# A change to a kernel

A Trainium2 kernel in Tile. Each change is traced through the code before it is run; then its result is given, and at the end why.

## The reference

~~~python
import math
import jax, jax.numpy as jnp
from jax import lax
import numpy as np
D_MODEL = 1024
BATCH = 1
SEQ = 1024
DEPTH = 2
N_MIXERS = 2
N_GLA = (DEPTH + 1) // 2
N_DIFF = DEPTH // 2
GLA_HEADS = 4
GLA_DK = D_MODEL // 2
GLA_DV = D_MODEL
GLA_HK = GLA_DK // GLA_HEADS
GLA_HV = GLA_DV // GLA_HEADS
GLA_GATE_RANK = 16
GLA_TAU = 16.0
GLA_CHUNK = 64
DIFF_HEADS = 8
DIFF_HEAD_DIM = D_MODEL // (2 * DIFF_HEADS)
Q_BLOCK = 128
D_FF = -(-8 * D_MODEL // (3 * 256)) * 256
NORM_EPS = 1e-6
SUBLN_EPS = 1e-5
kernel_name = "hybrid_gla_diffattn_swiglu"
def rmsnorm(x, g, eps=NORM_EPS):
    xf = x.astype(jnp.float32)
    y = xf * lax.rsqrt(jnp.mean(xf * xf, axis=-1, keepdims=True) + eps)
    return (y * g.astype(jnp.float32)).astype(x.dtype)
def gla_mixer(h, w_in, w_gate_a, w_gate_b, b_gate, g_norm, w_out):
    B, S, _ = h.shape
    H, HK, HV, C = GLA_HEADS, GLA_HK, GLA_HV, GLA_CHUNK
    N = S // C
    proj = h @ w_in
    q, k, v, r = jnp.split(proj, [GLA_DK, 2 * GLA_DK, 2 * GLA_DK + GLA_DV], axis=-1)
    gk = jax.nn.log_sigmoid(((h @ w_gate_a) @ w_gate_b + b_gate).astype(jnp.float32)) / GLA_TAU
    def to_chunks(t, d):
        return t.reshape(B, N, C, H, d).transpose(1, 0, 3, 2, 4).astype(jnp.float32)
    qc = to_chunks(q, HK) * (HK ** -0.5)
    kc = to_chunks(k, HK)
    vc = to_chunks(v, HV)
    gc = to_chunks(gk, HK)
    causal = jnp.tril(jnp.ones((C, C), dtype=bool))
    def step(state, inp):
        qi, ki, vi, gi = inp
        b = jnp.cumsum(gi, axis=-2)
        o_inter = jnp.einsum('bhck,bhkv->bhcv', qi * jnp.exp(b), state)
        rel = b[:, :, :, None, :] - b[:, :, None, :, :]
        rel = jnp.where(causal[:, :, None], rel, -jnp.inf)
        attn = jnp.einsum('bhik,bhjk,bhijk->bhij', qi, ki, jnp.exp(rel))
        o = o_inter + jnp.einsum('bhij,bhjv->bhiv', attn, vi)
        b_last = b[:, :, -1:, :]
        new_state = (jnp.exp(b_last[:, :, 0, :, None]) * state
                     + jnp.einsum('bhck,bhcv->bhkv', ki * jnp.exp(b_last - b), vi))
        return new_state, o
    state0 = jnp.zeros((B, H, HK, HV), jnp.float32)
    _, o = lax.scan(step, state0, (qc, kc, vc, gc))
    o = o.transpose(1, 0, 3, 2, 4).reshape(B, S, H, HV)
    o = rmsnorm(o, g_norm).astype(h.dtype)
    o = o.reshape(B, S, GLA_DV) * jax.nn.silu(r)
    return o @ w_out
def diff_mixer(h, w_in, lam_q1, lam_k1, lam_q2, lam_k2, g_norm, w_out, lambda_init):
    B, S, _ = h.shape
    H, d = DIFF_HEADS, DIFF_HEAD_DIM
    proj = h @ w_in
    q, k, v = jnp.split(proj, 3, axis=-1)
    q = q.reshape(B, S, H, 2, d).transpose(0, 2, 3, 1, 4)
    k = k.reshape(B, S, H, 2, d).transpose(0, 2, 3, 1, 4)
    v = v.reshape(B, S, H, 2 * d).transpose(0, 2, 1, 3)
    lam = (jnp.exp(jnp.sum(lam_q1.astype(jnp.float32) * lam_k1.astype(jnp.float32)))
           - jnp.exp(jnp.sum(lam_q2.astype(jnp.float32) * lam_k2.astype(jnp.float32)))
           + lambda_init)
    scale = d ** -0.5
    outs = []
    for blk in range(S // Q_BLOCK):
        q0, kend = blk * Q_BLOCK, (blk + 1) * Q_BLOCK
        qb = q[:, :, :, q0:kend]
        kb = k[:, :, :, :kend]
        vb = v[:, :, :kend]
        s = jnp.einsum('bhcqd,bhckd->bhcqk', qb, kb).astype(jnp.float32) * scale
        qpos = q0 + jnp.arange(Q_BLOCK)
        kpos = jnp.arange(kend)
        s = jnp.where(kpos[None, :] <= qpos[:, None], s, -jnp.inf)
        p = jax.nn.softmax(s, axis=-1)
        a = p[:, :, 0] - lam * p[:, :, 1]
        outs.append(jnp.einsum('bhqk,bhkv->bhqv', a.astype(vb.dtype), vb))
    o = jnp.concatenate(outs, axis=2)
    o = rmsnorm(o, g_norm, SUBLN_EPS) * (1.0 - lambda_init)
    o = o.astype(h.dtype).transpose(0, 2, 1, 3).reshape(B, S, H * 2 * d)
    return o @ w_out
def swiglu(h, w_in, w_out):
    gate, up = jnp.split(h @ w_in, 2, axis=-1)
    return (jax.nn.silu(gate) * up) @ w_out
def setup_inputs(seed: int = 0) -> dict:
    key = jax.random.key(seed)
    ks = jax.random.split(key, 20)
    D = D_MODEL
    def w(k, shape, fan_in):
        return jax.random.normal(k, shape, jnp.float32) * fan_in ** -0.5
    def gain(k, shape):
        return 1.0 + 0.02 * jax.random.normal(k, shape, jnp.float32)
    gla_in_w = 2 * GLA_DK + 2 * GLA_DV
    return {
        "x": jax.random.normal(ks[0], (BATCH, SEQ, D), jnp.float32),
        "gla_w_in": w(ks[1], (N_GLA, D, gla_in_w), D),
        "gla_w_gate_a": w(ks[2], (N_GLA, D, GLA_GATE_RANK), D),
        "gla_w_gate_b": w(ks[3], (N_GLA, GLA_GATE_RANK, GLA_DK), GLA_GATE_RANK),
        "gla_b_gate": 0.1 * jax.random.normal(ks[4], (N_GLA, GLA_DK), jnp.float32),
        "gla_norm": gain(ks[5], (N_GLA, GLA_HV)),
        "gla_w_out": w(ks[6], (N_GLA, GLA_DV, D), GLA_DV),
        "diff_w_in": w(ks[7], (N_DIFF, D, 3 * D), D),
        "diff_lam_q1": 0.1 * jax.random.normal(ks[8], (N_DIFF, DIFF_HEAD_DIM), jnp.float32),
        "diff_lam_k1": 0.1 * jax.random.normal(ks[9], (N_DIFF, DIFF_HEAD_DIM), jnp.float32),
        "diff_lam_q2": 0.1 * jax.random.normal(ks[10], (N_DIFF, DIFF_HEAD_DIM), jnp.float32),
        "diff_lam_k2": 0.1 * jax.random.normal(ks[11], (N_DIFF, DIFF_HEAD_DIM), jnp.float32),
        "diff_norm": gain(ks[12], (N_DIFF, 2 * DIFF_HEAD_DIM)),
        "diff_w_out": w(ks[13], (N_DIFF, D, D), D),
        "norm_mixer": gain(ks[14], (DEPTH, D)),
        "norm_ffn": gain(ks[15], (DEPTH, D)),
        "ffn_w_in": w(ks[16], (DEPTH, D, 2 * D_FF), D),
        "ffn_w_out": w(ks[17], (DEPTH, D_FF, D), D_FF),
        "norm_final": gain(ks[18], (D,)),
    }
def reference(x, gla_w_in, gla_w_gate_a, gla_w_gate_b, gla_b_gate, gla_norm, gla_w_out,
              diff_w_in, diff_lam_q1, diff_lam_k1, diff_lam_q2, diff_lam_k2, diff_norm,
              diff_w_out, norm_mixer, norm_ffn, ffn_w_in, ffn_w_out, norm_final):
    for i in range(DEPTH):
        h = rmsnorm(x, norm_mixer[i])
        j = i // N_MIXERS
        if i % N_MIXERS == 0:
            y = gla_mixer(h, gla_w_in[j], gla_w_gate_a[j], gla_w_gate_b[j], gla_b_gate[j],
                          gla_norm[j], gla_w_out[j])
        else:
            lambda_init = 0.8 - 0.6 * math.exp(-0.3 * i)
            y = diff_mixer(h, diff_w_in[j], diff_lam_q1[j], diff_lam_k1[j], diff_lam_q2[j],
                           diff_lam_k2[j], diff_norm[j], diff_w_out[j], lambda_init)
        x = x + y
        x = x + swiglu(rmsnorm(x, norm_ffn[i]), ffn_w_in[i], ffn_w_out[i])
    return rmsnorm(x, norm_final)
_drawn_inputs = setup_inputs
def setup_inputs(seed=0):
    import zlib
    import numpy as np
    out = dict(_drawn_inputs(seed))
    spreads = {}
    factors = {'gla_norm': 3.797,
     'diff_lam_k1': 8.0,
     'diff_lam_q2': 8.0,
     'diff_norm': 6.419,
     'norm_ffn': 2.761,
     'norm_final': 2.902}
    for name, (base, spread) in spreads.items():
        noise = np.random.default_rng([zlib.crc32(name.encode()), seed]).standard_normal(out[name].shape)
        drawn = base * np.exp(spread * noise) if base else spread * noise
        out[name] = __import__('jax').numpy.asarray(drawn.astype(out[name].dtype))
    for name, factor in factors.items():
        out[name] = (out[name] * factor).astype(out[name].dtype)
    return out
~~~

## The kernel

This version passes the check below. Parts that the changes do not touch are left out, as marked.

~~~python
import math
from contextlib import ExitStack
import concourse.bass as bass
import concourse.tile as tile
from concourse import mybir
from concourse._compat import with_exitstack
F32 = mybir.dt.float32
F32R = mybir.dt.float32r
BF16 = mybir.dt.bfloat16
U8 = mybir.dt.uint8
AF = mybir.ActivationFunctionType
ALU = mybir.AluOpType
AX = mybir.AxisListType
P = 128
S = 1024
D = 1024
KD = D // P
NH = 2
HT = S // NH
GH = 4
CPH = HT // P
DH = 8
DFT = 22
LEVELS = (64, 32, 16, 8, 4, 2, 1)
LAMBDA_INIT = 0.8 - 0.6 * math.exp(-0.3 * 1)
def merge(main, filler):
    if not main:
        return list(filler)
    out, done = [], 0
    n, k = len(main), len(filler)
    for i, f in enumerate(main):
        out.append(f)
        upto = (i + 1) * k // n
        out.extend(filler[done:upto])
        done = upto
    return out
def emit(steps):
    for f in steps:
        f()
@with_exitstack
def trunk_kernel(ctx: ExitStack, tc: tile.TileContext, xT, gin, gv, ga, gb, gout,
                 din, dv, dout, fin, fout, vecs, lamv, outT):
    nc = tc.nc
    mm = nc.tensor.matmul
    const = ctx.enter_context(tc.tile_pool(name="const", bufs=1))
    xpool = ctx.enter_context(tc.tile_pool(name="xpool", bufs=1))
    hpool = ctx.enter_context(tc.tile_pool(name="hpool", bufs=1))
    wpool = ctx.enter_context(tc.tile_pool(name="wpool", bufs=4))
    tmp = ctx.enter_context(tc.tile_pool(name="tmp", bufs=2))
    ident = const.tile([P, P], F32, name="ident")
    identb = const.tile([P, P], BF16, name="identb")
    ones = const.tile([P, P], F32, name="ones")
    cmask = const.tile([P, P], BF16, name="cmask")
    vec = const.tile([P, 48], F32, name="vec")
    neglam = const.tile([P, 1], F32, name="neglam")
    gdiff = const.tile([P, 1], F32, name="gdiff")
    eps6 = const.tile([P, 1], F32, name="eps6")
    eps5 = const.tile([P, 1], F32, name="eps5")
    xt = [[xpool.tile([P, HT], F32, name=f"x{k}_{s}") for s in range(NH)] for k in range(KD)]
    for s in range(NH):
        for k in range(KD):
            nc.sync.dma_start(out=xt[k][s], in_=xT[k * P:(k + 1) * P, s * HT:(s + 1) * HT])
    nc.scalar.dma_start(out=vec, in_=vecs)
    nc.vector.memset(ones, 1.0)
    nc.vector.memset(eps6, 1e-6)
# ... lines 66 to 72 left out
    dots = const.tile([P, 2], F32, name="dots")
    def lam_consts():
        lamb = tmp.tile([P, HT], F32, name="sq", bufs=2)[:, :256].rearrange("p (a b) -> p a b", a=4)
        nc.scalar.dma_start(out=lamb, in_=lamv.partition_broadcast(P))
        pr = tmp.tile([P, HT], F32, name="sq", bufs=2)[:, :128].rearrange("p (a b) -> p a b", a=2)
        for i in range(2):
            nc.vector.tensor_tensor(out=pr[:, i, :], in0=lamb[:, 2 * i, :], in1=lamb[:, 2 * i + 1, :], op=ALU.mult)
        nc.vector.reduce_sum(out=dots, in_=pr, axis=AX.X)
        nc.scalar.activation(out=dots, in_=dots, func=AF.Exp)
        nc.vector.tensor_tensor(out=neglam, in0=dots[:, 1:2], in1=dots[:, 0:1], op=ALU.subtract)
        nc.vector.tensor_scalar(out=neglam, in0=neglam, scalar1=-LAMBDA_INIT, scalar2=None, op0=ALU.add)
        nc.vector.tensor_scalar(out=gdiff, in0=vec[:, 42:43], scalar1=1.0 - LAMBDA_INIT, scalar2=None,
                                op0=ALU.mult)
    def load_w(src, pool=None):
        raw = wpool.tile([P, 1024], F32, name="wraw", bufs=2)
        pool = pool or wpool
        hi = pool.tile([P, 1024], F32R, name="whi")
        lo = pool.tile([P, 1024], F32R, name="wlo")
        nc.sync.dma_start(out=raw, in_=src)
        nc.scalar.copy(out=hi, in_=raw)
        nc.vector.tensor_tensor(out=lo, in0=raw, in1=hi.bitcast(F32), op=ALU.subtract)
        return hi, lo
    def split(hi, lo, src):
        ins = nc.scalar.copy(out=hi, in_=src)
        nc.vector.tensor_tensor(out=lo, in0=src, in1=hi.bitcast(F32), op=ALU.subtract)
        return ins
    def mm3(ps, ahi, alo, bhi, blo, start, stop):
        mm(ps, ahi, bhi, start=start, stop=False)
        mm(ps, ahi, blo, start=False, stop=False)
        mm(ps, alo, bhi, start=False, stop=stop)
    gemm_ps = {}
    def exp_ln_table():
        return tc.keep_in_program_order(nc.scalar.preload_act_table_set("natural_log_exp_and_others"))
    def rstd_of(sqsum, n, eps, pspool, tag):
        ps = pspool.tile([P, HT], F32, name="ps_n", tag=tag)
        mm(ps, ones, sqsum, start=True, stop=True)
        rs = tmp.tile([P, HT], F32, name="rs", bufs=1)
        t = tmp.tile([P, HT], F32, name="sq", bufs=2)
        nc.scalar.activation(out=rs, in_=ps, func=AF.Ln, scale=1.0 / n, bias=eps6 if eps == 1e-6 else eps5)
        nc.scalar.activation(out=rs, in_=rs, func=AF.Exp, scale=-0.5)
        nc.vector.scalar_tensor_tensor(out=t, in0=ps, scalar=n * eps, in1=rs, op0=ALU.add, op1=ALU.mult)
        nc.vector.scalar_tensor_tensor(out=t, in0=t, scalar=-0.5 / n, in1=rs, op0=ALU.mult, op1=ALU.mult)
        nc.vector.scalar_tensor_tensor(out=rs, in0=t, scalar=1.5, in1=rs, op0=ALU.add, op1=ALU.mult)
        return rs
    def rms_stats(s):
        acc = tmp.tile([P, HT], F32, name="sqacc", bufs=1)
        for k in range(KD):
            if k == 0:
                nc.scalar.activation(out=acc, in_=xt[k][s], func=AF.Square)
            else:
                sq = tmp.tile([P, HT], F32, name="sq", bufs=2)
                nc.scalar.activation(out=sq, in_=xt[k][s], func=AF.Square)
                nc.vector.tensor_tensor(out=acc, in0=acc, in1=sq, op=ALU.add)
        return rstd_of(acc, D, 1e-6, gemm_ps["pool"], "psA")
    hh = [[None] * NH for _ in range(KD)]
    hl = [[None] * NH for _ in range(KD)]
    def norm_h(gcol, s):
        rs = rms_stats(s)
        for k in range(KD):
            t = tmp.tile([P, HT], F32, name="sq", bufs=2)
            nc.vector.scalar_tensor_tensor(out=t, in0=xt[k][s], scalar=vec[:, gcol + k:gcol + k + 1],
                                           in1=rs, op0=ALU.mult, op1=ALU.mult)
            hh[k][s] = hpool.tile([P, HT], F32R, name=f"hh{k}_{s}")
            hl[k][s] = hpool.tile([P, HT], F32R, name=f"hl{k}_{s}")
            split(hh[k][s], hl[k][s], t)
    def h_of(s):
        return [hh[k][s] for k in range(KD)], [hl[k][s] for k in range(KD)]
    def proj_half(w, s, ps):
        hi, lo = w
        for k in range(KD):
            mm3(ps, hi[:, k * P:(k + 1) * P], lo[:, k * P:(k + 1) * P], hh[k][s], hl[k][s],
                k == 0, k == KD - 1)
    def proj_group(items, s):
        for k in range(KD):
            for (hi, lo), ps in items:
                mm3(ps, hi[:, k * P:(k + 1) * P], lo[:, k * P:(k + 1) * P], hh[k][s], hl[k][s],
                    k == 0, k == KD - 1)
    def out_half(wts, acts, s, m, pool=None):
        pool = pool or gemm_ps["pool"]
        ps = pool.tile([P, HT], F32, name="psA")
        n = len(wts)
        for i, ((hi, lo), (ah, al)) in enumerate(zip(wts, acts)):
            mm3(ps, hi[:, m * P:(m + 1) * P], lo[:, m * P:(m + 1) * P], ah, al, i == 0, i == n - 1)
        nc.vector.tensor_tensor(out=xt[m][s], in0=xt[m][s], in1=ps, op=ALU.add)
    with ExitStack() as pc:
        gp = pc.enter_context(tc.tile_pool(name="gp", bufs=1))
        psA = pc.enter_context(tc.tile_pool(name="psA", bufs=3, space=bass.MemoryType.PSUM))
        psB = pc.enter_context(tc.tile_pool(name="psB", bufs=5, space=bass.MemoryType.PSUM))
        gemm_ps["pool"] = psA
        with tc.issue_after(nc.scalar.preload_act_table_set("natural_log_exp_and_others").ins):
            norm_h(0, 0)
        spare = {"s": None, "i": 0}
        def work():
            if spare["s"] is None:
                return gp.tile([P, HT], F32, name="u", bufs=5)
            i = spare["i"] = (spare["i"] + 1) % 22
            if i >= 16:
                return gp.tile([P, HT], F32, name="u", bufs=5)
            return hpool.tile([P, HT], F32, name="u", tag=f"h{'hl'[i % 2]}{i // 2}_{spare['s']}")
        gbt = gp.tile([P, 512], F32, name="gbt")
        nc.scalar.dma_start(out=gbt, in_=gb)
        attn = [gp.tile([P, HT], F32, name=f"attn{i}") for i in range(2)]
        g1 = [gp.tile([P, HT], F32, name=f"g1_{s}") for s in range(NH)]
        umat = gp.tile([P, P], F32, name="umat")
        masks = {}
        tl = {}
        def gate1(s):
            w = load_w(ga)
            ps = psA.tile([P, HT], F32, name="psA")
            proj_half(w, s, ps)
            nc.vector.tensor_copy(out=g1[s], in_=ps)
            nc.vector.memset(g1[s][32:33, :], 1.0)
        def build_masks():
# ... lines 186 to 190 left out
            for m in LEVELS + (0,):
# ... lines 192 to 194 left out
                mk = gp.tile([P, n], U8, name=f"mask{m}")
# ... lines 196 to 206 left out
        def qk_out(which, u, ps):
            t = gp.tile([P, HT], F32, name=which, bufs=2)
            if which == "q":
                nc.scalar.mul(t, ps, 128 ** -0.5)
            else:
                nc.scalar.copy(out=t, in_=ps)
            tl[which, u] = t
        def norm_late():
            with tc.issue_after(tl["done", GH - 2].ins):
                norm_h(0, 1)
        def qkv_steps(u):
            s, h = divmod(u, GH)
            steps = []
            def qk(which, idx):
                w = load_w(gin[idx])
                ps = psA.tile([P, HT], F32, name="psA")
                proj_half(w, s, ps)
                qk_out(which, u, ps)
            def vstep(t, c):
                if t == 0:
                    c["w"] = [load_w(gv[h, i]) for i in range(2)]
                if t % 2 == 0:
                    c["ps"] = psA.tile([P, HT], F32, name="psA")
                    tl["v", u, t // 2] = gp.tile([P, 2, 256], F32, name=f"v{t // 2}", bufs=2)
# ... lines 231 to 248 left out
        def r_steps(u):
            s, h = divmod(u, GH)
            def rstep(vt):
                w = load_w(gin[8 + 2 * h + vt])
                ps = psA.tile([P, HT], F32, name="psA")
                proj_half(w, s, ps)
                t = gp.tile([P, HT], F32, name=f"sr{vt}")
                nc.scalar.copy(out=t, in_=ps)
                tl["r", u, vt] = t
            return [lambda vt=vt: rstep(vt) for vt in range(2)]
        def unit_steps(u):
# ... lines 260 to 263 left out
            def gate():
                zp = psB.tile([P, HT], F32, name="psB")
# ... lines 266 to 274 left out
                bp = psB.tile([P, HT], F32, name="psB")
                for t in range(CPH):
                    mm(bp[:, t * P:(t + 1) * P], gk[:, t * P:(t + 1) * P], umat, start=True, stop=True)
                tl["b", u] = gp.tile([P, HT], F32, name="b", bufs=2)
                nc.scalar.copy(out=tl["b", u], in_=bp)
            tl["gate", u] = gate
            def level(m):
# ... lines 282 to 286 left out
                L = work()
                Lv = v4(L)
                ps = psB.tile([P, HT], F32, name="psB")
# ... lines 290 to 305 left out
            def diag():
                q, k = tl["q", u], tl["k", u]
                ps = psB.tile([P, HT], F32, name="psB")
                for t in range(CPH):
                    sl = slice(t * P, (t + 1) * P)
                    mm(ps[:, sl], k[:, sl], q[:, sl], start=True, stop=True)
                nc.vector.copy_predicated(out=at, mask=masks[0], data=ps)
            def kdec():
# ... lines 314 to 321 left out
                tp = psB.tile([P, HT], F32, name="psB")
# ... lines 323 to 326 left out
            def qdec():
                eb = work()
                nc.scalar.activation(out=eb, in_=tl["b", u], func=AF.Exp)
                c["last"] = gp.tile([P, CPH], F32, name="last", bufs=2)
                nc.vector.tensor_copy(out=c["last"], in_=eb.rearrange("p (c t) -> p c t", t=P)[:, :, P - 1])
                nc.vector.tensor_tensor(out=eb, in0=eb, in1=tl["q", u], op=ALU.mult)
                c["qe"] = eb
            def state():
                kdT, last = c["kdT"], c["last"]
                for t in range(c["n"]):
                    if t % 2 == 0:
                        kv = psB.tile([P, HT], F32, name="psB")
# ... lines 339 to 341 left out
                    if t == CPH - 1:
                        st = gp.tile([P, 256], F32, name=f"sth{h}")
                    else:
                        st = gp.tile([P, 256], F32, name="st", bufs=3)
# ... lines 346 to 351 left out
            def outp(vt):
                ps = psB.tile([P, HT], F32, name="psB")
                vs = slice(vt * P, (vt + 1) * P)
                for t in range(CPH):
                    cc = s * CPH + t
                    sl = slice(t * P, (t + 1) * P)
                    mm(ps[:, sl], tl["v", u, t // 2][:, t % 2, vs], at[:, sl], start=True, stop=cc == 0)
                    if cc > 0:
                        mm(ps[:, sl], tl["s", h, cc][:, vs], c["qe"][:, sl], start=False, stop=True)
                o = work()
                nc.scalar.copy(out=o, in_=ps)
                c["o", vt] = o
            def norm():
                for vt in range(2):
                    nc.scalar.activation(out=tl["r", u, vt], in_=tl["r", u, vt], func=AF.Silu)
                with tc.issue_after(exp_ln_table().ins):
                    norm2()
            def norm2():
                acc = tmp.tile([P, HT], F32, name="sqacc", bufs=1)
                sq = tmp.tile([P, HT], F32, name="sq", bufs=2)
# ... lines 372 to 375 left out
                for vt in range(2):
# ... lines 377 to 380 left out
                    oh = gp.tile([P, HT], F32R, name=f"oh{vt}", bufs=1)
                    ol = gp.tile([P, HT], F32R, name=f"ol{vt}", bufs=1)
# ... lines 383 to 397 left out
        def out_steps(u):
            s, h = divmod(u, GH)
            c = {}
            def one(m):
                if m == 0:
                    c["w"] = [load_w(gout[(2 * h + i) * P:(2 * h + i + 1) * P, :]) for i in range(2)]
                out_half(c["w"], [tl["on", u, vt] for vt in range(2)], s, m)
            return [lambda m=m: one(m) for m in range(KD)]
        w0 = [load_w(ga), load_w(gin[0]), load_w(gin[4])]
        pss = [psA.tile([P, HT], F32, name="psA") for _ in range(3)]
        proj_group(list(zip(w0, pss)), 0)
        nc.vector.tensor_copy(out=g1[0], in_=pss[0])
        nc.vector.memset(g1[0][32:33, :], 1.0)
# ... lines 411 to 415 left out
        NU = NH * GH
        units = [unit_steps(0)]
        tl["gate", 0]()
        for u in range(NU):
            fill = r_steps(u)
# ... lines 421 to 424 left out
            spare["s"] = {0: 1, 1: 1, 2: 1, 4: 0, 5: 0, 6: 0}.get(u)
            st = units[u]
            if u + 1 < NU:
                units.append(unit_steps(u + 1))
                if u + 1 == GH:
                    fill.append(tl["gate", u + 1])
                else:
                    st = st[:7] + [tl["gate", u + 1]] + st[7:]
            emit(merge(st, fill))
            if u == NU - 2:
                with tc.issue_after(tl["done", u].ins):
                    norm_h(16, 0)
        emit(out_steps(NU - 1))
    def swiglu(layer, gcol, next_norm, first=0, post=None):
        with ExitStack() as pc:
            fp = pc.enter_context(tc.tile_pool(name=f"fp{layer}", bufs=2, reuse_waits="tile"))
            psF = pc.enter_context(tc.tile_pool(name=f"psF{layer}", bufs=5, space=bass.MemoryType.PSUM,
                                                reuse_waits="tile"))
            psA = pc.enter_context(tc.tile_pool(name=f"psA{layer}", bufs=3, space=bass.MemoryType.PSUM,
                                                reuse_waits="tile"))
            gemm_ps["pool"] = psA
            acts = {}
            wts = {}
            def load_in(f):
                wts[f] = (load_w(fin[layer, f]), load_w(fin[layer, DFT + f]))
            def inp(f, s):
                wg, wu = wts[f]
                pg = psA.tile([P, HT], F32, name="psA")
                proj_half(wg, s, pg)
                pu = psA.tile([P, HT], F32, name="psA")
                proj_half(wu, s, pu)
                sg = fp.tile([P, HT], F32, name="sg")
                nc.scalar.activation(out=sg, in_=pg, func=AF.Silu)
                nc.vector.tensor_tensor(out=sg, in0=sg, in1=pu, op=ALU.mult)
                ah = fp.tile([P, HT], F32R, name="ah", bufs=8)
                al = fp.tile([P, HT], F32R, name="al", bufs=8)
                split(ah, al, sg)
                acts[f, s] = (ah, al)
            def load_out(fs, pool):
                return [load_w(fout[layer, f * P:(f + 1) * P, :], pool) for f in fs]
            def outp(w, fs, s):
                for m in range(KD):
                    out_half(w, [acts[f, s] for f in fs], s, m, psF)
            load_in(0)
            load_in(1)
            inp(0, first)
            inp(1, first)
            norm_h(gcol, 1 - first)
            inp(0, 1 - first)
            inp(1, 1 - first)
            NC = DFT // 2
            for c in range(1, NC):
                for f in (2 * c, 2 * c + 1):
                    load_in(f)
                    inp(f, 0)
                    inp(f, 1)
                if c < NC - 1:
                    w = load_out((2 * c - 2, 2 * c - 1), fp)
                    outp(w, (2 * c - 2, 2 * c - 1), 0)
                    outp(w, (2 * c - 2, 2 * c - 1), 1)
            pre = exp_ln_table()
            fa, fb = (2 * NC - 4, 2 * NC - 3), (2 * NC - 2, 2 * NC - 1)
            wa = load_out(fa, fp)
            wb = load_out(fb, None)
            outp(wa, fa, 0)
            outp(wb, fb, 0)
            with tc.issue_after(pre.ins):
                next_norm()
            outp(wa, fa, 1)
            outp(wb, fb, 1)
            if post is not None:
                post()
    swiglu(0, 16, lambda: norm_h(8, 0))
    with ExitStack() as pc:
        ap = pc.enter_context(tc.tile_pool(name="ap", bufs=1, reuse_waits="tile"))
        psS = pc.enter_context(tc.tile_pool(name="psS", bufs=2, space=bass.MemoryType.PSUM, reuse_waits="tile"))
        psC = pc.enter_context(tc.tile_pool(name="psC", bufs=1, space=bass.MemoryType.PSUM, reuse_waits="tile"))
        psA = pc.enter_context(tc.tile_pool(name="psD", bufs=2, space=bass.MemoryType.PSUM, reuse_waits="tile"))
        gemm_ps["pool"] = psA
        ql = [[ap.tile([P, HT], F32R, name=f"ql{i}_{m}") for m in range(2)] for i in range(2)]
        for i in range(2):
# ... lines 506 to 509 left out
        def dproj_steps(n):
            cq, ck, cv = {}, {}, {}
            def qstep(s):
                if "w" not in cq:
                    cq["w"] = load_w(din[n])
                ps = psA.tile([P, HT], F32, name="psA")
                proj_half(cq["w"], s, ps)
                for m in range(2):
                    src = ps[64 * m:64 * m + 64, :]
                    hi = ap.tile([P, HT], F32R, name=f"qh{m}", bufs=2)
                    nc.scalar.copy(out=hi[0:64, :], in_=src)
                    nc.scalar.copy(out=hi[64:128, :], in_=src)
                    nc.vector.tensor_tensor(out=ql[s][m][0:64, :], in0=src, in1=hi[0:64, :].bitcast(F32),
                                            op=ALU.subtract)
                    tl["q", n, s, m] = (hi, ql[s][m])
            def kstep(s):
                if "w" not in ck:
                    ck["w"] = load_w(din[DH + n])
                ps = psA.tile([P, HT], F32, name="psA")
                proj_half(ck["w"], s, ps)
                for m in range(2):
                    src = ps[64 * m:64 * m + 64, :]
                    kk = ap.tile([P, HT], F32R, name=f"kk{m}", bufs=3)
                    nc.scalar.copy(out=kk[0:64, :], in_=src)
                    nc.vector.tensor_tensor(out=kk[64:128, :], in0=src, in1=kk[0:64, :].bitcast(F32),
                                            op=ALU.subtract)
                    tl["k", n, s, m] = kk
            def vstep(t):
                if t == 0:
                    cv["w"] = [load_w(dv[n // 2, i]) for i in range(2)]
                    tl["v", n // 2] = ap.tile([P, 8, 256], F32, name="vd", bufs=1)
                if t % 2 == 0:
                    cv["ps"] = psA.tile([P, HT], F32, name="psA")
# ... lines 543 to 552 left out
            Q = [lambda s=s: qstep(s) for s in range(NH)]
            K = [lambda s=s: kstep(s) for s in range(NH)]
            V = [lambda t=t: vstep(t) for t in range(8)] if n % 2 == 0 else []
            return Q, K, V
        def att_steps(n, s):
            v = n % 2
            c = {}
            def scores(i):
                W = (i + 1) * P
                o = (i % CPH) * P
                sums = []
                for m in range(2):
                    qh, qlo = tl["q", n, s, m]
                    sp = psS.tile([P, S], F32, name="sp")
# ... lines 567 to 575 left out
                    mx = ap.tile([P, 1], F32, name="mx", bufs=4)
                    nc.vector.reduce_max(out=mx, in_=sp[:, :W], axis=AX.X)
                    nc.vector.tensor_scalar(out=mx, in0=mx, scalar1=-scale, scalar2=None, op0=ALU.mult)
                    p = ap.tile([P, S], F32, name=f"p{m}", bufs=2 - m)
                    sm = ap.tile([P, 1], F32, name="sm", bufs=6)
# ... lines 581 to 591 left out
            def values(i):
                o = (i % CPH) * P
                p0 = c["p", i, 0]
                aT = ap.tile([P, S], F32, name="aT", bufs=1)
                for b0 in range(0, i + 1, 4):
                    nb = min(4, i + 1 - b0)
                    tp = psC.tile([P, HT], F32, name="psC")
# ... lines 599 to 601 left out
                if o == 0:
                    c["op"] = psC.tile([P, HT], F32, name="psO")
# ... lines 604 to 606 left out
            def dnorm():
                o = tmp.tile([P, HT], F32, name="sqacc", bufs=1)
                nc.scalar.copy(out=o, in_=c["op"])
                sq = tmp.tile([P, HT], F32, name="sq", bufs=2)
                nc.scalar.activation(out=sq, in_=o, func=AF.Square)
                rs = rstd_of(sq, 128, 1e-5, psC, "psC")
                nc.vector.scalar_tensor_tensor(out=o, in0=o, scalar=gdiff, in1=rs, op0=ALU.mult, op1=ALU.mult)
                oh = ap.tile([P, HT], F32R, name="doh", bufs=2)
                ol = ap.tile([P, HT], F32R, name="dol", bufs=2)
                split(oh, ol, o)
                tl["on", n, s] = (oh, ol)
# ... lines 618 to 625 left out
        def dout_steps(n, s):
            c = wout.setdefault(n, {})
            def one(m):
                if "w" not in c:
                    c["w"] = [load_w(dout[n * P:(n + 1) * P, :])]
                out_half(c["w"], [tl["on", n, s]], s, m)
            return [lambda m=m: one(m) for m in range(KD)]
        wout = {}
        proj = [dproj_steps(n) for n in range(DH)]
        Q, K, V = proj[0]
        emit([Q[0], K[0]] + V[:4])
        norm_h(8, 1)
        for n in range(DH - 1):
            Q, K, V = proj[n]
            dprev = dout_steps(n - 1, 1) if n > 0 else []
            if n > 0 and V:
                emit([Q[1], K[1]] + V[:4])
                emit(merge(att_steps(n, 0), merge(dprev, V[4:])))
            else:
                emit(merge(att_steps(n, 0), [Q[1], K[1]] + merge(dprev, V[4:])))
            Q, K, V = proj[n + 1]
# ... lines 647 to 650 left out
        emit(dout_steps(n, 1))
        norm_h(24, 1)
        emit(att_steps(n, 0))
        emit(dout_steps(n, 0))
    def final(s):
        rs = rms_stats(s)
        for k in range(KD):
            nc.vector.scalar_tensor_tensor(out=xt[k][s], in0=xt[k][s], scalar=vec[:, 32 + k:33 + k], in1=rs,
                                           op0=ALU.mult, op1=ALU.mult)
            nc.sync.dma_start(out=outT[k * P:(k + 1) * P, s * HT:(s + 1) * HT], in_=xt[k][s])
    swiglu(1, 24, lambda: final(0), first=1, post=lambda: final(1))
def _layout(i):
    import numpy as np
    f = lambda a: np.ascontiguousarray(np.asarray(a))
    def mtiles(w):
        k, m = w.shape
        return f(w.reshape(k // P, P, m // P, P).transpose(2, 1, 0, 3).reshape(m // P, P, (k // P) * P))
    def vtiles(w):
        k, m = w.shape
        return f(w.reshape(2, 4, P, m // 256, 256).transpose(3, 0, 2, 1, 4).reshape(m // 256, 2, P, 1024))
    a = {n: np.asarray(v) for n, v in i.items()}
    gw, dw = a["gla_w_in"][0], a["diff_w_in"][0]
    out = {}
    out["xT"] = f(a["x"][0].T)
    out["gin"] = mtiles(np.concatenate([gw[:, :1024], gw[:, 2048:]], axis=1))
    out["gv"] = vtiles(gw[:, 1024:2048])
    out["ga"] = mtiles(np.pad(a["gla_w_gate_a"][0], ((0, 0), (0, 112))))[0]
    gb = np.zeros((P, 512), np.float32)
    gb[:16] = a["gla_w_gate_b"][0]
    gb[32] = a["gla_b_gate"][0]
    out["gb"] = gb
    out["gout"] = f(a["gla_w_out"][0])
    out["din"] = mtiles(dw[:, :2048])
    out["dv"] = vtiles(dw[:, 2048:])
    out["dout"] = f(a["diff_w_out"][0])
    out["fin"] = f(np.stack([mtiles(a["ffn_w_in"][l]) for l in range(2)]))
    out["fout"] = f(a["ffn_w_out"])
    col = lambda v: v.reshape(-1, P).T
    vecs = np.zeros((P, 48), np.float32)
    for j, v in enumerate((a["norm_mixer"][0], a["norm_mixer"][1], a["norm_ffn"][0], a["norm_ffn"][1],
                           a["norm_final"])):
        vecs[:, 8 * j:8 * j + 8] = col(v)
    vecs[:, 40:42] = col(a["gla_norm"][0])
    vecs[:, 42:43] = col(a["diff_norm"][0])
    out["vecs"] = vecs
    out["lamv"] = f(np.stack([a[n][0] for n in ("diff_lam_q1", "diff_lam_k1", "diff_lam_q2", "diff_lam_k2")]))
    return out
_ORDER = ["xT", "gin", "gv", "ga", "gb", "gout", "din", "dv", "dout", "fin", "fout", "vecs", "lamv"]
def kernel(**inputs):
# ... lines 700 to 707 left out
    for name in _ORDER:
        a = lay[name]
        arrays[f"in_{name}"] = a
        args.append(nc.dram_tensor(f"in_{name}", a.shape, _mybir.dt.from_np(a.dtype), kind="ExternalInput").ap())
    args.append(nc.dram_tensor("out_0", (D, S), _mybir.dt.float32, kind="ExternalOutput").ap())
# ... lines 713 to 717 left out
~~~

## The check

Each version is built for the chip and then run in the instruction-level simulator with its race detector on. The run must end, and the outputs must be finite and agree with the reference within bounds. A version can fail by a data race, a semaphore race, a deadlock, NaN or inf, wrong values, a read of memory that it has not written, or a refusal by the build. The simulator fills memory that was never written with NaN and refuses most reads of bytes that still belong to an earlier tile. Tile gives a tile its slot at its first write; tiles of one tag take their slots in the order in which the code first writes them, while other ready work may be reordered; a deadlock over slots is found when the kernel is built. The race detector takes semaphore waits and drains, with what follows from them, as order. Queue order serves between TensorE's matmuls and transposes, except in the row-tile case below; on another engine it does not order a compute instruction's write after an earlier compute instruction's read, whatever the distance. It also counts as data races, when nothing orders them, two engines on one PSUM bank and 32-partition quadrant, reads included; two matmuls from different row tiles of one tiling mode into one bank and quadrant; and two Pool instructions in which different Q7 cores both read or both write the same 16 partitions, the cores being counted from each operand's start partition. A wait on an engine's compute instruction covers its earlier compute instructions. Most reads of SBUF or PSUM bytes last written under another tensor's name are refused, padding included.

## Change 1, to the kernel above

~~~diff
--- before.py
+++ after.py
@@ -21,6 +21,7 @@
 CPH = HT // P
 DH = 8
 DFT = 22
+KS = 3
 LEVELS = (64, 32, 16, 8, 4, 2, 1)
 LAMBDA_INIT = 0.8 - 0.6 * math.exp(-0.3 * 1)
 def merge(main, filler):
@@ -45,7 +46,6 @@
     const = ctx.enter_context(tc.tile_pool(name="const", bufs=1))
     xpool = ctx.enter_context(tc.tile_pool(name="xpool", bufs=1))
     hpool = ctx.enter_context(tc.tile_pool(name="hpool", bufs=1))
-    wpool = ctx.enter_context(tc.tile_pool(name="wpool", bufs=4))
     tmp = ctx.enter_context(tc.tile_pool(name="tmp", bufs=2))
     ident = const.tile([P, P], F32, name="ident")
     identb = const.tile([P, P], BF16, name="identb")
@@ -83,11 +83,11 @@
         nc.vector.tensor_scalar(out=neglam, in0=neglam, scalar1=-LAMBDA_INIT, scalar2=None, op0=ALU.add)
         nc.vector.tensor_scalar(out=gdiff, in0=vec[:, 42:43], scalar1=1.0 - LAMBDA_INIT, scalar2=None,
                                 op0=ALU.mult)
-    def load_w(src, pool=None):
-        raw = wpool.tile([P, 1024], F32, name="wraw", bufs=2)
-        pool = pool or wpool
-        hi = pool.tile([P, 1024], F32R, name="whi")
-        lo = pool.tile([P, 1024], F32R, name="wlo")
+    wp = {}
+    def load_w(src):
+        raw = wp["pool"].tile([P, 1024], F32, name="wraw", bufs=2)
+        hi = wp["pool"].tile([P, 1024], F32R, name="whi")
+        lo = wp["pool"].tile([P, 1024], F32R, name="wlo")
         nc.sync.dma_start(out=raw, in_=src)
         nc.scalar.copy(out=hi, in_=raw)
         nc.vector.tensor_tensor(out=lo, in0=raw, in1=hi.bitcast(F32), op=ALU.subtract)
@@ -155,6 +155,7 @@
             mm3(ps, hi[:, m * P:(m + 1) * P], lo[:, m * P:(m + 1) * P], ah, al, i == 0, i == n - 1)
         nc.vector.tensor_tensor(out=xt[m][s], in0=xt[m][s], in1=ps, op=ALU.add)
     with ExitStack() as pc:
+        wp["pool"] = pc.enter_context(tc.tile_pool(name="wpool0", bufs=4))
         gp = pc.enter_context(tc.tile_pool(name="gp", bufs=1))
         psA = pc.enter_context(tc.tile_pool(name="psA", bufs=3, space=bass.MemoryType.PSUM))
         psB = pc.enter_context(tc.tile_pool(name="psB", bufs=5, space=bass.MemoryType.PSUM))
@@ -436,66 +437,253 @@
                     norm_h(16, 0)
         emit(out_steps(NU - 1))
     def swiglu(layer, gcol, next_norm, first=0, post=None):
+        a, b = first, 1 - first
+        JS = range(KS)
+        KP = range(2 * KS, KD)
         with ExitStack() as pc:
-            fp = pc.enter_context(tc.tile_pool(name=f"fp{layer}", bufs=2, reuse_waits="tile"))
-            psF = pc.enter_context(tc.tile_pool(name=f"psF{layer}", bufs=5, space=bass.MemoryType.PSUM,
+            fp = pc.enter_context(tc.tile_pool(name=f"fp{layer}", bufs=1, reuse_waits="tile"))
+            psP = pc.enter_context(tc.tile_pool(name=f"psP{layer}", bufs=6, space=bass.MemoryType.PSUM,
                                                 reuse_waits="tile"))
-            psA = pc.enter_context(tc.tile_pool(name=f"psA{layer}", bufs=3, space=bass.MemoryType.PSUM,
+            psF = pc.enter_context(tc.tile_pool(name=f"psF{layer}", bufs=2, space=bass.MemoryType.PSUM,
                                                 reuse_waits="tile"))
-            gemm_ps["pool"] = psA
-            acts = {}
-            wts = {}
-            def load_in(f):
-                wts[f] = (load_w(fin[layer, f]), load_w(fin[layer, DFT + f]))
-            def inp(f, s):
-                wg, wu = wts[f]
-                pg = psA.tile([P, HT], F32, name="psA")
-                proj_half(wg, s, pg)
-                pu = psA.tile([P, HT], F32, name="psA")
-                proj_half(wu, s, pu)
-                sg = fp.tile([P, HT], F32, name="sg")
-                nc.scalar.activation(out=sg, in_=pg, func=AF.Silu)
-                nc.vector.tensor_tensor(out=sg, in0=sg, in1=pu, op=ALU.mult)
-                ah = fp.tile([P, HT], F32R, name="ah", bufs=8)
-                al = fp.tile([P, HT], F32R, name="al", bufs=8)
-                split(ah, al, sg)
+            gemm_ps["pool"] = psF
+            acts, W, st = {}, {}, {}
+            W1 = 2 * KS * P
+            def bank():
+                return psP.tile([P, HT], F32, name="psP")
+            def ftile(name, shape=HT, dt=F32, bufs=1):
+                return fp.tile([P, shape], dt, name=name, bufs=bufs)
+            def blocks(hi, lo, n, o=0):
+                return [(hi[:, o + j * P:o + (j + 1) * P], lo[:, o + j * P:o + (j + 1) * P]) for j in range(n)]
+            def prep_gate(f, early=False):
+                w = W[f] = {}
+                raw = w["raw_g"] = ftile("wraw", 1024, bufs=2)
+                nc.sync.dma_start(out=raw, in_=fin[layer, f])
+                if early:
+                    g = []
+                    for i in range(2):
+                        hi, lo = ftile("woh", dt=F32R, bufs=2), ftile("wol", dt=F32R, bufs=2)
+                        split(hi, lo, raw[:, i * 512:(i + 1) * 512])
+                        g += blocks(hi, lo, 4)
+                else:
+                    hi, lo = ftile("gh", 1024, F32R), ftile("gl", 1024, F32R)
+                    split(hi, lo, raw)
+                    g = blocks(hi, lo, KD)
+                w["A11"], w["A12"], w["Ag"] = g[:KS], g[KS:2 * KS], g[2 * KS:]
+            def prep_up(f):
+                w = W[f]
+                rg = w["raw_g"]
+                ru = ftile("wraw", 1024, bufs=2)
+                nc.sync.dma_start(out=ru, in_=fin[layer, DFT + f])
+                n = KS * P
+                tt = nc.vector.tensor_tensor
+                uh, ul = ftile("uh", 1024 - n, F32R), ftile("ul", 1024 - n, F32R)
+                split(uh, ul, ru[:, n:])
+                u = blocks(uh, ul, KD - KS)
+                w["A22"], w["Au"] = u[:KS], u[KS:]
+                tt(out=rg[:, :n], in0=rg[:, :n], in1=ru[:, :n], op=ALU.subtract)
+                tt(out=ru[:, :n], in0=ru[:, :n], in1=ru[:, n:2 * n], op=ALU.add)
+                tt(out=ru[:, n:2 * n], in0=ru[:, n:2 * n], in1=rg[:, :n], op=ALU.subtract)
+                s12h, s12l = ftile("s12h", 2 * n, F32R), ftile("s12l", 2 * n, F32R)
+                split(s12h, s12l, ru[:, :2 * n])
+                tt(out=rg[:, n:2 * n], in0=rg[:, n:2 * n], in1=ru[:, n:2 * n], op=ALU.subtract)
+                s34h, s34l = ftile("s34h", 2 * n, F32R), ftile("s34l", 2 * n, F32R)
+                split(s34h, s34l, rg[:, :2 * n])
+                w["S1"], w["S2"] = blocks(s12h, s12l, KS), blocks(s12h, s12l, KS, n)
+                w["S3"], w["S4"] = blocks(s34h, s34l, KS), blocks(s34h, s34l, KS, n)
+            def prod(ps, terms, cont=False):
+                n = len(terms)
+                for i, ((ah, al), (bh, bl)) in enumerate(terms):
+                    s = i == 0 and not cont
+                    mm(ps, ah, bh, start=s, stop=False, skip_group_check=cont)
+                    mm(ps, ah, bl, start=False, stop=False, skip_group_check=cont)
+                    mm(ps, al, bh, start=False, stop=i == n - 1, skip_group_check=cont)
+            B = {}
+            def plain(s):
+                return [(hh[k][s], hl[k][s]) for k in KP]
+            def pairs(f, wn, bn):
+                return list(zip(W[f][wn], B[bn]))
+            tt = nc.vector.tensor_tensor
+            def t_p1(f, early):
+                return ftile("ah", bufs=4) if early else tmp.tile([P, HT], F32, name="rs", bufs=1)
+            def first_part(f, early=False):
+                d = st[f] = {}
+                d["A"] = bank()
+                prod(d["A"], pairs(f, "A11", "B11"))
+                d["p1"] = t_p1(f, early)
+                nc.scalar.copy(out=d["p1"], in_=d["A"])
+            def p2(f):
+                d = st[f]
+                prod(d["A"], pairs(f, "A12", "B21") + list(zip(W[f]["Ag"], plain(a))), cont=True)
+                d["sg"] = ftile("sg")
+                nc.scalar.activation(out=d["sg"], in_=d["A"], func=AF.Silu)
+            def p6(f):
+                d = st[f]
+                d["B"] = bank()
+                prod(d["B"], pairs(f, "S2", "T2"))
+                d["u2"] = tmp.tile([P, HT], F32, name="sq", bufs=2)
+                tt(out=d["u2"], in0=d["p1"], in1=d["B"], op=ALU.add)
+            def p5(f):
+                d = st[f]
+                d["C"] = bank()
+                prod(d["C"], pairs(f, "S1", "T1"))
+                d["p5"] = tmp.tile([P, HT], F32, name="sqacc", bufs=1)
+                nc.scalar.copy(out=d["p5"], in_=d["C"])
+            def plain_up_b(f):
+                d = st[f]
+                if len(KP):
+                    d["H"] = bank()
+                    prod(d["H"], list(zip(W[f]["Au"], plain(b))))
+            def p7(f):
+                d = st[f]
+                prod(d["B"], pairs(f, "S3", "T3"), cont=True)
+                d["u3"] = tmp.tile([P, HT], F32, name="sq", bufs=2)
+                tt(out=d["u3"], in0=d["p1"], in1=d["B"], op=ALU.add)
+            def p3(f, early=False):
+                d = st[f]
+                terms = pairs(f, "S4", "B22") + list(zip(W[f]["Ag"], plain(b)))
+                if early:
+                    d["G"] = bank()
+                    prod(d["G"], terms)
+                else:
+                    prod(d["C"], terms, cont=True)
+            def p3_out(f):
+                d = st[f]
+                if "G" in d:
+                    tt(out=d["u2"], in0=d["u2"], in1=d["p5"], op=ALU.add)
+                    tt(out=d["u2"], in0=d["u2"], in1=d["G"], op=ALU.add)
+                else:
+                    tt(out=d["u2"], in0=d["u2"], in1=d["C"], op=ALU.add)
+                nc.scalar.activation(out=d["u2"], in_=d["u2"], func=AF.Silu)
+                if "H" in d:
+                    tt(out=d["p5"], in0=d["p5"], in1=d["H"], op=ALU.add)
+            def p4(f):
+                d = st[f]
+                prod(d["B"], pairs(f, "A22", "T4") + list(zip(W[f]["Au"], plain(a))), cont=True)
+                tt(out=d["p1"], in0=d["p1"], in1=d["B"], op=ALU.add)
+                finish(f, a, d["p1"], d["sg"])
+                tt(out=d["u3"], in0=d["u3"], in1=d["p5"], op=ALU.add)
+                finish(f, b, d["u3"], d["u2"])
+            def finish(f, s, up, gate):
+                tt(out=up, in0=up, in1=gate, op=ALU.mult)
+                ah, al = act_tiles(f, s)
+                split(ah, al, up)
                 acts[f, s] = (ah, al)
-            def load_out(fs, pool):
-                return [load_w(fout[layer, f * P:(f + 1) * P, :], pool) for f in fs]
-            def outp(w, fs, s):
-                for m in range(KD):
-                    out_half(w, [acts[f, s] for f in fs], s, m, psF)
-            load_in(0)
-            load_in(1)
-            inp(0, first)
-            inp(1, first)
-            norm_h(gcol, 1 - first)
-            inp(0, 1 - first)
-            inp(1, 1 - first)
+            def act_tiles(f, s):
+                if f >= DFT - 2 and s == b:
+                    i = f - (DFT - 2)
+                    return [hpool.tile([P, HT], F32R, name=f"h{c}{i}_{b}") for c in "hl"]
+                return ftile("ah", dt=F32R, bufs=4), ftile("al", dt=F32R, bufs=4)
+            def load_out(f, mh, tiles=None):
+                raw = ftile("woraw", bufs=2)
+                nc.sync.dma_start(out=raw, in_=fout[layer, f * P:(f + 1) * P, mh * HT:(mh + 1) * HT])
+                if tiles is None:
+                    tiles = ftile("woh", dt=F32R, bufs=2), ftile("wol", dt=F32R, bufs=2)
+                split(*tiles, raw)
+                return tiles
+            def outp(w, fs, s, mh):
+                for i in range(4):
+                    m = 4 * mh + i
+                    ps = psF.tile([P, HT], F32, name="psA")
+                    for j, (hi, lo) in enumerate(w):
+                        mm3(ps, hi[:, i * P:(i + 1) * P], lo[:, i * P:(i + 1) * P], *acts[fs[j], s],
+                            j == 0, j == len(w) - 1)
+                    tt(out=xt[m][s], in0=xt[m][s], in1=ps, op=ALU.add)
+            def out_chunk(fs, ss):
+                for mh in range(2):
+                    w = [load_out(f, mh) for f in fs]
+                    for s in ss:
+                        outp(w, fs, s, mh)
+            def t_tiles(n, j):
+                if n == 1:
+                    return [hpool.tile([P, HT], F32R, name=f"h{c}{j}_{b}") for c in "hl"]
+                return [ftile(f"t{n}{c}{j}", dt=F32R) for c in "hl"]
+            def whole(t, k):
+                tt(out=t, in0=hh[k][a].bitcast(F32), in1=hl[k][a].bitcast(F32), op=ALU.add)
+                return t
+            def normed(k, rs, t):
+                nc.vector.scalar_tensor_tensor(out=t, in0=xt[k][b], scalar=vec[:, gcol + k:gcol + k + 1],
+                                               in1=rs, op0=ALU.mult, op1=ALU.mult)
+                return t
+            def keep(k, t):
+                hh[k][b] = hpool.tile([P, HT], F32R, name=f"hh{k}_{b}")
+                hl[k][b] = hpool.tile([P, HT], F32R, name=f"hl{k}_{b}")
+                split(hh[k][b], hl[k][b], t)
+            def norm_b():
+                c["d11"] = [whole(ftile(f"t4h{j}"), j) for j in JS]
+                c["d21"] = [whole(ftile(f"t3l{j}"), KS + j) for j in JS]
+                rs = c["rs"] = rms_stats(b)
+                for k in KP:
+                    keep(k, normed(k, rs, tmp.tile([P, HT], F32, name="sq", bufs=2)))
+                c["t22"] = []
+                for j in JS:
+                    t = normed(KS + j, rs, ftile("al", bufs=4))
+                    keep(KS + j, t)
+                    c["t22"].append(t)
+                B["B22"] = [(hh[KS + j][b], hl[KS + j][b]) for j in JS]
+            def combos():
+                t1, t2, t4 = c["d11"], c["t22"], c["d21"]
+                t3 = [ftile("ah" if j > 3 - KS else "al", bufs=4) for j in JS]
+                for j in JS:
+                    normed(j, c["rs"], t3[j])
+                    tt(out=t1[j], in0=t3[j], in1=t1[j], op=ALU.subtract)
+                    tt(out=t3[j], in0=t2[j], in1=t3[j], op=ALU.subtract)
+                    tt(out=t2[j], in0=t2[j], in1=t1[j], op=ALU.subtract)
+                    tt(out=t4[j], in0=t4[j], in1=t2[j], op=ALU.subtract)
+                for n, t in ((2, t2), (1, t1), (4, t4), (3, t3)):
+                    B[f"T{n}"] = [t_tiles(n, j) for j in JS]
+                    for j in JS:
+                        split(*B[f"T{n}"][j], t[j])
+            c = {}
+            B["B11"] = [(hh[j][a], hl[j][a]) for j in JS]
+            B["B21"] = [(hh[KS + j][a], hl[KS + j][a]) for j in JS]
+            prep_gate(0)
+            first_part(0, True)
+            p2(0)
+            prep_up(0)
+            prep_gate(1, True)
+            first_part(1, True)
+            p2(1)
+            norm_b()
+            plain_up_b(0)
+            p3(0, True)
+            combos()
+            p6(0)
+            p5(0)
+            p7(0)
+            p3_out(0)
+            p4(0)
             NC = DFT // 2
-            for c in range(1, NC):
-                for f in (2 * c, 2 * c + 1):
-                    load_in(f)
-                    inp(f, 0)
-                    inp(f, 1)
-                if c < NC - 1:
-                    w = load_out((2 * c - 2, 2 * c - 1), fp)
-                    outp(w, (2 * c - 2, 2 * c - 1), 0)
-                    outp(w, (2 * c - 2, 2 * c - 1), 1)
-            pre = exp_ln_table()
-            fa, fb = (2 * NC - 4, 2 * NC - 3), (2 * NC - 2, 2 * NC - 1)
-            wa = load_out(fa, fp)
-            wb = load_out(fb, None)
-            outp(wa, fa, 0)
-            outp(wb, fb, 0)
-            with tc.issue_after(pre.ins):
+            for i in range(NC):
+                for f in (2 * i, 2 * i + 1):
+                    if f == 0:
+                        continue
+                    if f > 1:
+                        prep_gate(f)
+                    prep_up(f)
+                    if f > 1:
+                        first_part(f)
+                    p6(f)
+                    p5(f)
+                    plain_up_b(f)
+                    if f > 1:
+                        p2(f)
+                    p7(f)
+                    p3(f)
+                    p3_out(f)
+                    p4(f)
+                out_chunk((2 * i, 2 * i + 1), (a, b) if i < NC - 2 else (a,))
+            with tc.issue_after(exp_ln_table().ins):
                 next_norm()
-            outp(wa, fa, 1)
-            outp(wb, fb, 1)
+            fs = tuple(range(DFT - 4, DFT))
+            slots = [[(2, 0), (2, 1), (2, 2), (3, 0)], [(3, 1), (3, 2), (4, 0), (4, 1)]]
+            for mh in range(2):
+                outp([load_out(f, mh, t_tiles(*slots[mh][i])) for i, f in enumerate(fs)], fs, b, mh)
             if post is not None:
                 post()
     swiglu(0, 16, lambda: norm_h(8, 0))
     with ExitStack() as pc:
+        wp["pool"] = pc.enter_context(tc.tile_pool(name="wpool1", bufs=4, reuse_waits="tile"))
         ap = pc.enter_context(tc.tile_pool(name="ap", bufs=1, reuse_waits="tile"))
         psS = pc.enter_context(tc.tile_pool(name="psS", bufs=2, space=bass.MemoryType.PSUM, reuse_waits="tile"))
         psC = pc.enter_context(tc.tile_pool(name="psC", bufs=1, space=bass.MemoryType.PSUM, reuse_waits="tile"))
@@ -658,7 +846,7 @@
             nc.vector.scalar_tensor_tensor(out=xt[k][s], in0=xt[k][s], scalar=vec[:, 32 + k:33 + k], in1=rs,
                                            op0=ALU.mult, op1=ALU.mult)
             nc.sync.dma_start(out=outT[k * P:(k + 1) * P, s * HT:(s + 1) * HT], in_=xt[k][s])
-    swiglu(1, 24, lambda: final(0), first=1, post=lambda: final(1))
+    swiglu(1, 24, lambda: final(1), first=1, post=lambda: final(0))
 def _layout(i):
     import numpy as np
     f = lambda a: np.ascontiguousarray(np.asarray(a))
~~~

### Trace

1. Hunks in order.
- `KS = 3`: split size for the feed-forward contraction.
- The global `wpool` goes. `load_w` takes `wp["pool"]`, which is `wpool0` in the GLA scope and `wpool1` in the attention scope.
- `swiglu` is rewritten: pools `fp` (bufs 1), `psP` (6 banks) and `psF` (2 banks). A seven-product scheme covers contraction blocks 0-5, and blocks 6 and 7 (`KP`) are plain. `tmp` tags `rs`, `sq`, `sqacc` and hpool tags `h{h,l}{0..2}_b` get second uses.
- The last call swaps to `final(1)` as `next_norm` and `final(0)` as `post`.

2. Does any `load_w` run without an open pool? The printed calls sit in the GLA and attention scopes, and `swiglu` no longer calls it. Lines 231-248, 647-650 and similar are hidden; no printed caller outside the old `load_out` passes a second argument. Closed on the printed lines.

3. Is the algebra right? With n=384, `rg[:n]` = A11-A21 = S3 and `ru[:n]` = A21+A22 = S1. `ru[n:2n]` = A22-S3 = A21+A22-A11 = S2, and `rg[n:2n]` = A12-S2 = S4. `uh, ul` are split from `ru[:, n:]` before that region is overwritten, 640 columns, so 3 blocks for `A22` and 2 for `Au`.
On the other side, `t1` = B12-B11, `t3` = B22-B12, `t2` = B22-T1, `t4` = B21-T2, which is the usual T4 negated and is therefore added.
Outputs: gate a is P1+P2+`Ag`·a. Gate b is P1+P6+P5+P3+`Ag`·b. Up a is P1+P6+P7+P4+`Au`·a. Up b is `u3`+`p5` with `H` added into `p5`. All four match.

4. Do the continued accumulations hold? `first_part` starts bank A with `start=True`; `p2` goes on with `start=False`. The Trainium skill's PSUM page says a matmul without `first_mm` adds where the bit is set, and that `last_mm` has no effect, so P2 adds to P1. Each bank is a separate `psP` tile, so no other group clears its bits. The copies between (`p1`, `u2`, `u3`, `p5`) read the same tile, and Tile orders the next matmul after that read. Bank C, with P5 then P3, behaves alike. Closed.

5. Is there room? `fp` in KiB: wraw 8, gh/gl 8, uh/ul 5, s12 6, s34 6, woh/wol 8, ah/al 16, sg 2, woraw 4, T2-T4 36: 99 KiB, or 101376 bytes. Standing pools: xpool 32768, hpool 65536, tmp 8192, const about 1900. The sum is about 209770 against about 212,800. As a second measure, the attention scope holds 40 KiB of weights plus ql 8, qh 8, kk 12, vd 8, p 12, aT 4, doh/dol 8: at least 100 KiB over the same base, more than `fp`. PSUM is 6+2 = 8 banks. Fits.

6. The start of `swiglu`: does a slot cycle arise? `sg` has one buffer. `sg(0)` is read in `p4(0)`, yet `p2(1)` writes `sg(1)` earlier in the code. That Silu must wait for `finish(0, a, ...)`. Does `p4(0)` need anything held by it? Bank A1 stays occupied. The banks first written up to `p4(0)` are A0, A1, H0, G0, B0, C0: exactly six, so none waits for A1. The products for f=0 use gh, uh, s12, s34 of f=0, and `woh` of f=1 is not wanted by f=0. The blocked Silu is passed by other ready ScalarE work; the pinned table preload, with the norm issued after it, is outside this stretch. No cycle.

7. Tag `ah`, four slots: p1(0), p1(1), t3[1], t3[2] (`j > 0`). The fifth, act(0,a), needs a t3 slot, freed when T3 is split in `combos`. Act(0,b) takes the other. Act(1,a) takes p1(0)'s slot after `finish(0,a)`, and act(1,b) takes p1(1)'s after `finish(1,a)`. Tag `al`: three `t22` and t3[0], all freed by the T2 and T3 splits. Then act(2,a) waits for `out_chunk((0,1))`, which precedes it.

8. Staging tiles: `d11` lies in `t4h{j}` and `d21` in `t3l{j}`. The split order is T2, T1, T4, T3. T1 consumes `d11` before T4 writes `t4h`; T4 consumes `d21` before T3 writes `t3l`. Source and target are never one slot. `rs` from `norm_b` is last read in `combos`; `p1(2)`, its next holder, comes after. Early `p1` deliberately uses `ah`.

9. hpool: blocks 0-2 of half b are not kept, so tags `hh0_b`..`hl2_b` hold T1, while blocks 3-7 go through `keep`. The readers of half b are `B22` (3-5) and `KP` (6, 7). No read reaches a stale `hh[0..2][b]`.

10. The end: `act_tiles(20, b)` takes `hh0_b`, still owned by T1[0], which `p5(21)` reads later in the code. Does `p5(21)` need that split? It needs s12(21), whose old tile is free after p5(20), a wraw pair freed by `prep_up(20)`, the gh/gl and uh/ul slots freed by the products of `p3(20)` and `p4(20)`, and a bank. Order A20,B20,C20,H20,A21,B21,C21: C21 takes A20's slot, free after the Silu of `p2(20)`. `p5`'s `sqacc` is free once `u3 += p5` and is only for the copy anyway. p1(21) waits for `finish(20,a)`, which writes `ah`, a slot freed by `out_chunk` of 18/19 on half a. u2(21) takes u2(20)'s slot after the multiply, which precedes the blocked split; u3(20) stays held, and only u3(21) in `p7(21)` wants it. So `p5(21)` proceeds and releases T1. No cycle.

11. Last chunk: half b of 18..21 uses `ah/al` for 18, 19 and hpool for 20, 21. Weights enter T2, T3, T4 tiles, all distinct over `slots`, after their last products. Half b's chunks up to i=8 were done in `out_chunk`, so features 0-17 plus 18-21 are each added once; half a has all eleven chunks. `next_norm` works on half a, complete by then: `norm_h(8, 0)` with a=0, `final(1)` with a=1. `post` comes after half b. Correct pairing.

12. Operands: each added `tt` has at most one PSUM input and all start at partition 0. The matmul operands are F32R tiles from `split`. The names `c`, `a`, `b` are not clobbered, since comprehension variables are local. `skip_group_check` is taken as a builder keyword. No GpSimd or narrow PSUM write is added.

13. Precision: the sums enlarge operands by a small factor and every product still uses hi·hi, hi·lo, lo·hi, so the error grows modestly from a near-fp32 base. The bound is not printed; this is a slight risk only.

14. Weighing: no fault found. The riskiest access is the write of act(20,b) into T1's slot, closed by `p5(21)` needing `S1`, T1 and a bank freed by `p2(20)`, and nothing that waits for that write. Residual doubt is scheduling around slots and tolerance. The forecast is a pass.

Verdict before the run: it passes the check (chance of passing: 80 in 100).

### Result

The version passed the check.

## Why change 1 passed

A near version gave wrong values:

~~~text
output 0 (1, 1024, 1024): relative error 1.759e-01 (under 2e-2 is asked for); farthest at (0, 406, 643): 0.06911157071590424 for -4.065275192260742
~~~

From that version to this one:

~~~diff
--- before.py
+++ after.py
@@ -847,5 +847,5 @@
                                            op0=ALU.mult, op1=ALU.mult)
             nc.sync.dma_start(out=outT[k * P:(k + 1) * P, s * HT:(s + 1) * HT], in_=xt[k][s])
-    swiglu(1, 24, lambda: final(0), first=1, post=lambda: final(1))
+    swiglu(1, 24, lambda: final(1), first=1, post=lambda: final(0))
 def _layout(i):
     import numpy as np
~~~

The place most easily broken is the order of the two halves at the end of `swiglu`. The new code takes `a, b = first, 1 - first`, and `out_chunk(..., (a, b) if i < NC - 2 else (a,))` leaves half b without feature blocks 18 to 21, 4 of `DFT = 22`. Then `next_norm()` runs, and only afterwards do `outp(...)` for half b and `post()`.

With `first=1`, a is 1 and b is 0. The passing line runs `final(1)` on the complete half and `final(0)` last. The near version ran `final(0)` first. That function scales `xt[k][0]` in place and stores it to `outT`; the four missing blocks are added afterwards into tiles that are never stored again. The reported element, row 406, lies below `HT = 512`, so in half 0, and 1.759e-01 fits the loss. The message does not name the line, but this call is the only difference.

In the old kernel half 0 was always finished first: `outp(wa, fa, 0)`, `outp(wb, fb, 0)`, whatever `first` was, so `final(0)` belonged there. Layer 0 has a = 0, so `norm_h(8, 0)` is right. The deciding rule, that a half is stored only after its last addition, comes from the code. Tile orders accesses as traced; it does not correct a wrong program order.

On a chip. No chip run of this version is shown, and a pass in the simulator leaves that open.

The trace in hindsight. The forecast was right. Step 11 decided it: half b lacks 18 to 21 until the last `outp`, half a has all eleven chunks, and "`final(1)` with a=1" is the correct pairing.

The recount agrees: 99 KiB for `fp`, eight PSUM banks, six banks before `p4(0)`, eight distinct `slots`, seven products.

Step 2 left the hidden lines open, step 12 took `skip_group_check` as a builder keyword, and step 13 had no printed bound. The result settles these for the build and simulator, as it does the slot orders of steps 6, 7 and 10. Step 14 named the T1 slot as the riskiest access; the near run shows that the half order was a live risk too.

To carry over. When a rewrite changes which half of the data is finished first, check every caller's callbacks for each value of the order argument: a callback that scales in place and stores must run after the last addition to its half.
